# A change to a kernel

A Trainium2 kernel in raw Bass. Each change is traced through the code before it is run; then its result is given, and at the end why.

## The inputs

From the reference program:

~~~python
D_MODEL = 1024
BATCH = 1
SEQ = 256
DEPTH = 1
DEC_BATCH = 8
DEC_SEQ = 8
PAST_LEN = 2048
PAGE_SIZE = 128
D_MIX = D_MODEL
D_CONV = D_MIX // 2
D_HGRN = D_MIX - D_CONV
CONV_WIDTH = 3
CONV_GROUPS = 8
HGRN_EXPAND = 128
HGRN_HEADS = D_HGRN // HGRN_EXPAND
DK = HGRN_EXPAND
DV = D_HGRN // HGRN_HEADS
CHUNK = 64
N_EXPERTS = 32
TOP_K = 4
D_FF = D_MODEL
SWIGLU_LIMIT = 7.0
SWIGLU_ALPHA = 1.702
EPS = 1e-6
D_PROJ = 3 * D_CONV + 4 * D_HGRN
kernel_name = "hybrid_shortconv_hgrn2_moe_step"
_drawn_inputs = setup_inputs
def setup_inputs(seed: int = 0) -> dict:
    key = jax.random.key(seed)
    ks = jax.random.split(key, 24)
    nrm = lambda k, s, sc: jax.random.normal(k, s, jnp.float32) * sc
    return {
        "x_prompt": nrm(ks[0], (BATCH, SEQ, D_MODEL), 1.0),
        "x_sample": nrm(ks[1], (DEC_BATCH, DEC_SEQ, D_MODEL), 1.0),
        "state_conv": nrm(ks[2], (DEPTH, DEC_BATCH, CONV_WIDTH - 1, D_CONV), 1.0),
        "state_hgrn": nrm(ks[3], (DEPTH, DEC_BATCH, HGRN_HEADS, DK, DV), 0.3),
        "lb_logits": nrm(ks[4], (DEPTH + 1, D_HGRN), 0.5),
        "norm_mix_w": 1.0 + nrm(ks[5], (DEPTH, D_MODEL), 0.02),
        "w_in": nrm(ks[6], (DEPTH, D_MODEL, D_PROJ), D_MODEL ** -0.5),
        "conv_w": nrm(ks[7], (DEPTH, CONV_WIDTH, D_CONV), CONV_WIDTH ** -0.5),
        "conv_b": nrm(ks[8], (DEPTH, D_CONV), 0.01),
        "gnorm_w": 1.0 + nrm(ks[9], (DEPTH, D_HGRN), 0.02),
        "w_out": nrm(ks[10], (DEPTH, D_MIX, D_MODEL), D_MIX ** -0.5),
        "norm_ffn_w": 1.0 + nrm(ks[11], (DEPTH, D_MODEL), 0.02),
        "router_w": nrm(ks[12], (DEPTH, D_MODEL, N_EXPERTS), D_MODEL ** -0.5),
        "router_b": nrm(ks[13], (DEPTH, N_EXPERTS), 0.01),
        "w_gate": nrm(ks[14], (DEPTH, N_EXPERTS, D_MODEL, D_FF), D_MODEL ** -0.5),
        "b_gate": nrm(ks[15], (DEPTH, N_EXPERTS, D_FF), 0.01),
        "w_up": nrm(ks[16], (DEPTH, N_EXPERTS, D_MODEL, D_FF), D_MODEL ** -0.5),
        "b_up": nrm(ks[17], (DEPTH, N_EXPERTS, D_FF), 0.01),
        "w_down": nrm(ks[18], (DEPTH, N_EXPERTS, D_FF, D_MODEL), D_FF ** -0.5),
        "b_down": nrm(ks[19], (DEPTH, N_EXPERTS, D_MODEL), 0.01),
        "final_norm_w": 1.0 + nrm(ks[20], (D_MODEL,), 0.02),
    }
def setup_inputs(seed=0):
    import zlib
    import numpy as np
    out = dict(_drawn_inputs(seed))
    spreads = {}
    factors = {'b_gate': 8.0, 'b_up': 22.028, 'b_down': 8.0, 'final_norm_w': 8.622}
    for name, (base, spread) in spreads.items():
        noise = np.random.default_rng([zlib.crc32(name.encode()), seed]).standard_normal(out[name].shape)
        drawn = base * np.exp(spread * noise) if base else spread * noise
        out[name] = __import__('jax').numpy.asarray(drawn.astype(out[name].dtype))
    for name, factor in factors.items():
        out[name] = (out[name] * factor).astype(out[name].dtype)
    return out
~~~

## The kernel

This version passes the check below. Parts that the changes do not touch are left out, as marked.

~~~python
import concourse.bass as bass
from concourse import mybir
from contextlib import ExitStack
def hybrid_shortconv_hgrn2_moe_step(nc, A):
    f32, bf16, u8 = mybir.dt.float32, mybir.dt.bfloat16, mybir.dt.uint8
    i32, u32 = mybir.dt.int32, mybir.dt.uint32
    ALU, ACT, AX = mybir.AluOpType, mybir.ActivationFunctionType, mybir.AxisListType
    D = 1024
    KT = D // 128
    NP, NSEQ, LS = 256, 8, 8
    NT = NP + NSEQ * LS
    TOK = [(0, 128), (128, 128), (256, 64)]
    NH = 4
    E = 32
    SLOTS = 64
    ROUNDS = NT // SLOTS
    HALF = D // 2
    WIDE = [D, D, HALF]
# ... lines 19 to 21 left out
    NR = 16
    W_CHUNK = {"f": (2, 8), "q": (4, 6), "i": (6, 10), "g": (8, 12), "cg": (10, 2), "vc": (12, 4), "bg": (14, 0)}
    L_S0, L_BIAS, L_WOUT, L_EXP = 0, 18, 20, 24
    LPE = 12
    PER_BODY = 4
    BODIES = E // PER_BODY
# ... lines 28 to 33 stand in the diff
    UNITS = ([("f", h) for h in range(NH)] + [("q", h) for h in range(NH)]
             + [("i", c, b) for c in range(2) for b in range(2)] + [("i", 0, 2)] + [("g", h) for h in range(NH)]
             + [("cg", c) for c in range(NH)] + [("vc", c) for c in range(NH)] + [("bg", c) for c in range(NH)])
    UIDX = {u: n for n, u in enumerate(UNITS)}
# ... lines 38 to 43 left out
    for n, u in enumerate(UNITS):
# ... lines 45 to 50 left out
    LAST = [0, 6, 3]
# ... lines 52 to 56 left out
    with ctx:
        def sb(name, shape, dt=f32):
            return ctx.enter_context(nc.sbuf_tensor(name, shape, dt))
        def sem(name):
            return ctx.enter_context(nc.semaphore(name))
        ring = sb("ring", [128, NR, 2048])
        x = sb("x", [128, 2 * D + HALF])
        R1 = sb("R1", [128, 5120])
        R2 = sb("R2", [128, 2560])
        R3 = sb("R3", [128, 4608])
        R4 = sb("R4", [128, 2632])
        def view(region, at, pattern=None, **kw):
            n = 1
            for v in kw.pop("shape"):
                n *= v
            ap = region[:, at:at + n]
            return ap.rearrange(pattern, **kw) if pattern else ap
        xb = [x[:, 0:D], x[:, D:2 * D], x[:, 2 * D:2 * D + HALF]]
        hT = view(R1, 0, "p (k t) -> p k t", shape=(8, NT), k=8)
        qP = view(R1, 2560, "p (h t) -> p h t", shape=(4, NT), h=4)
        kS = view(R1, 3840, "p (h t) -> p h t", shape=(4, NT), h=4)
        vSel = [view(R1, at, "p (b d) -> p b d", shape=(4, 128), b=4) for at in (2560, 3072)]
        h2p = R1[:, 0:4608].bitcast(bf16).rearrange("p (s b d) -> p s b d", s=3, b=3)
        yout = view(R1, 0, "p (b d) -> p b d", shape=(3, D), b=3)
        junk2 = view(R1, 3072, shape=(D,))
        mixT = view(R2, 0, "p (k t) -> p k t", shape=(8, NT), k=8)
# ... lines 83 to 89 stand in the diff
        v = view(R3, 3072, "p (b d) -> p b d", shape=(3, 512), b=3)
        xs = [view(R1, 2560, shape=(D,)), view(R1, 3584, shape=(D,)), view(R2, 0, shape=(HALF,))]
        histRows = view(R3, 3072, shape=(512,))
        maskIn = view(R3, 3584, "p (l t) -> p l t", shape=(NLEV, 128), l=NLEV)
        h2f = view(R3, 0, "p (b d) -> p b d", shape=(2, D), b=2)
        kTok = view(R3, 1280, "p (n d) -> p n d", shape=(10, 128), n=10)
        stP = view(R3, 0, "p (h d) -> p h d", shape=(4, 128), h=4)
        tailT = view(R3, 4096, shape=(512,))
        x2T = view(R3, 3072, "p (k t) -> p k t", shape=(8, 128), k=8)
        ga, gs, gu, gt, xgs, xgT, hidT, yrest, hid = [view(R3, 512 * n, shape=(512,)) for n in range(9)]
        ysb = R1[:, 4608:5120].bitcast(bf16).rearrange("p (s d) -> p s d", s=2)
        ysb = [ysb[:, 0, :], ysb[:, 1, :], R4[:, 2240:2496].bitcast(bf16)]
        cv = view(R4, 0, "p (c t) -> p c t", shape=(4, NT), c=4)
        u = view(R4, 1280, "p (c t) -> p c t", shape=(4, NT + 2 + 2 * NSEQ), c=4)
        junk = view(R4, 0, shape=(D,))
        bias3 = R4[:, 0:1536].bitcast(bf16).rearrange("p (m d) -> p m d", m=3)
        oh = view(R4, 1536, "p (b k e) -> p b k e", shape=(3, TOPK, E), b=3, k=TOPK)
        PT = R4[:, 1920:1920 + NT].bitcast(bf16).rearrange("p (n t) -> p n t", n=2)
        consts = sb("consts", [128, 128 * 4 + 34 + 8 + 8 + 32])
        ident, tri, ones, iota2 = [consts[:, 128 * n:128 * n + 128] for n in range(4)]
# ... lines 110 to 121 left out
        rw = sb("rw", [128, 8, E])
        rb = sb("rb", [128, E])
# ... lines 124 to 130 left out
        st = sb("st", [128, 24])
        f8 = sb("f8", [128, 4, NSEQ])
        lg = sb("lg", [128, 3, E])
# ... lines 134 to 136 left out
        comb = sb("comb", [128, 3, E + 1])
        sel = sb("sel", [128, 3, E], bf16)
        posm = sb("posm", [128, 3, E + 1])
        cmax = sb("cmax", [128, 1])
        roundsT = sb("rounds", [128, 1], i32)
        P = sb("P", [128, 4, 2 * SLOTS], bf16)
        eh = sb("eh", [128, 2, SLOTS], bf16)
        ps = ctx.enter_context(nc.psum_tensor("ps", [128, 8, 512], f32))
# ... lines 145 to 150 stand in the diff
        s0In, biasIn, fnwIn = sem("s0_in"), sem("bias_in"), sem("fnw_in")
        s0Out, stOut, tailOut, yOut = sem("s0_out"), sem("state_out"), sem("tail_out"), sem("y_out")
        parMM, histMM, xTMM, projMM, levMM, oMM = sem("par_mm"), sem("hist_mm"), sem("xT_mm"), sem("proj_mm"), sem("lev_mm"), sem("o_mm")
        s0qMM, s0qOut = sem("s0q_mm"), sem("s0q_out")
        ssMM, kTokMM, stPMM, stSMM, tailMM = sem("ss_mm"), sem("ktok_mm"), sem("stp_mm"), sem("sts_mm"), sem("tail_mm")
        woutMM, x2TMM, lgMM, posMM = sem("wout_mm"), sem("x2T_mm"), sem("lg_mm"), sem("pos_mm")
        wUsed = sem("w_used")
# ... lines 158 to 164 left out
        sigDone, xgOut, gtOut, hidTOut = sem("sig_done"), sem("xg_out"), sem("gt_out"), sem("hidT_out")
# ... lines 166 to 175 left out
        posShift, zeroed, moeDone, finDone, normed = sem("pos_shift"), sem("zeroed"), sem("moe_done"), sem("fin_done"), sem("normed")
        lastMM = sem("last_mm")
        yHigh, yRest, yMid, yLow = sem("y_high"), sem("y_rest"), sem("y_mid"), sem("y_low")
        aloneP, aloneV, aloneT = sem("alone_pool"), sem("alone_dve"), sem("alone_pe")
# ... lines 180 to 186 stand in the diff
        w_out = A["w_out"][0].rearrange("(k p) n -> p k n", p=128)
        w_exp = [A[n][0].rearrange("e (p j) n -> e p (j n)", j=8) for n in ("w_gate", "w_up", "w_down")]
        b_exp = [A[n][0] for n in ("b_gate", "b_up", "b_down")]
        s0 = ring[:, L_S0:L_S0 + 2, :].rearrange("p s (n d) -> p (s n) d", d=128)
        s0v = s0.rearrange("p (b h) d -> p b h d", h=NH)
        biasRaw = ring[:, L_BIAS % NR:L_BIAS % NR + 2, :].rearrange("p s n -> p (s n)")
        def slot_k(L, cols):
            return ring[:, L % NR, :].rearrange("p (k n) -> p k n", n=cols)
# ... lines 195 to 198 left out
        START = 1
        def bank(h):
            return 2 + 2 * (h % 2) + h // 2
        def credit(eng, *sems):
            for s in sems:
                eng.sem_inc(s, START)
        def count_of_rounds(eng):
            return eng.value_load(roundsT[0:1, :], min_val=1, max_val=ROUNDS)
        def further_rounds(eng, one_round, close_round=lambda r: None, rounds=None):
            rounds = count_of_rounds(eng) if rounds is None else rounds
# ... lines 209 to 222 left out
        def _(sp):
            def load_matrix(e, m, s):
                sp.dma_start(ring[:, s:s + 4, :].rearrange("p s n -> p (s n)"), w_exp[m][e]).then_inc(ringIn[s], 16)
            def load_half(e, m, s, half, arrived):
# ... lines 227 to 234 stand in the diff
                sp.dma_start(xb[b], A["x_prompt"][0, t0:t0 + n, :]).then_inc(xIn[b], 16)
            sp.dma_start(ident, A["consts"][:, 0:128]).then_inc(identIn, 16)
            xs_in = A["x_sample"].rearrange("s t d -> (s t) d")
            for half in range(2):
                sp.dma_start(xb[2][64 * half:64 * half + 64], xs_in[:, HALF * half:HALF * half + HALF]).then_inc(xIn[2], 16)
            sp.dma_start(consts[:, 128:], A["consts"][:, 128:]).then_inc(constIn, 16)
# ... lines 241 to 244 left out
            sp.dma_start(s0, A["state_hgrn"][0].rearrange("b h k v -> k (b h) v")).then_inc(s0In, 16)
# ... lines 246 to 248 left out
            sp.wait_ge(projMM, load_done(L_BIAS + 1 - NR))
            for m in range(3):
                for part in range(4):
                    sp.dma_start(biasRaw[32 * part:32 * part + 32, D * m:D * m + D], b_exp[m]).then_inc(biasIn, 16)
            for c in range(4):
                sp.wait_ge(projMM, load_done(L_WOUT + c - NR))
                sp.dma_start(slot_k(L_WOUT + c, D), w_out[:, 2 * c:2 * c + 2, :]).then_inc(ringIn[(L_WOUT + c) % NR], 16)
# ... lines 256 to 279 stand in the diff
            sp.sem_inc(endIn, 16)
            def body(first, it, halves=False, ends=False):
# ... lines 282 to 289 stand in the diff
                            load_quarter(e, m, s, 2, lateIn[s // 4])
                            sp.wait_ge(wUsed, used(4))
                            load_quarter(e, m, s, 3, endIn)
                        else:
                            sp.wait_ge(wUsed, used(4))
                            load_half(e, m, s, 1, lateIn[s // 4])
                    else:
# ... lines 297 to 305 stand in the diff
                body(0, it)
            for n in range(BODIES - FINE, BODIES):
                body(0, n, halves=True, ends=n == BODIES - 1)
            sp.wait_ge(roundsDone, 1)
            def all_loads(r):
                with sp.Fori(0, BODIES) as it:
                    body(r * (LPE * E), it)
            further_rounds(sp, all_loads)
            yp = A["y_prompt"][0].rearrange("(b p) d -> b p d", p=128)
            ys = A["y_sample"].rearrange("s t d -> (s t) d")
            for b in range(2):
                sp.wait_ge(finDone, b + 1)
                sp.dma_start(yp[b], yout[:, b, :]).then_inc(yOut, 16)
            sp.wait_ge(finDone, 3)
            for half in range(2):
                sp.dma_start(ys[:, HALF * half:HALF * half + HALF], yout[64 * half:64 * half + 64, 2, 0:HALF]).then_inc(yOut, 16)
# ... lines 322 to 326 left out
        def _(pool):
            credit(pool, ehDone)
            pool.wait_ge(xIn[2], 32)
            pool.dma_start(rw[:], A["router_w"][0].rearrange("(k p) e -> p k e", p=128)).then_inc(routerIn, 16)
            pool.dma_start(rb[:], A["router_b"][0].partition_broadcast(128)).then_inc(routerIn, 16)
            pool.wait_ge(s0qMM, 2)
            pool.wait_ge(f8Out, 1)
            for h in range(NH):
                pool.tensor_tensor(s0v[:, :, h, :], s0v[:, :, h, :], f8[:, h, :].unsqueeze(2).broadcast_to([128, 8, 128]),
                                   ALU.mult).then_inc(s0Scaled, 1)
            pool.wait_ge(oMM, NH)
            for p in range(2):
                pool.tensor_tensor(vSel[p], v[:, 2, 128 * p:128 * p + 128].unsqueeze(1).broadcast_to([128, 4, 128]),
                                   seqMask[:, 0:4].unsqueeze(2).broadcast_to([128, 4, 128]), ALU.mult).then_inc(vSelDone, 1)
            pool.wait_ge(stSOut, NH)
            pool.dma_start(A["new_hgrn_sample"][0].rearrange("b h k v -> k (b h) v"), s0).then_inc(s0Out, 16)
            for n in range(2):
                pool.wait_ge(unitOut[n], UNITS_OF[n])
            pool.tensor_copy(tail[:, :, 0:2], u[:, :, NP:NP + 2])
# ... lines 346 to 355 stand in the diff
            pool.wait_ge(tailIn, 1)
            def one_round(r):
                pool.wait_ge(ehDone, r * (E + 1) + START)
                pool.wait_ge(wUsed, r * (LPE * E) + START)
                pick(slice(0, 1), 0)
                with pool.Fori(0, BODIES) as it:
                    for j in range(PER_BODY):
                        pool.wait_ge(wUsed, r * (LPE * E) + (it * (LPE * PER_BODY) + LPE * j) + START)
                        pick(bass.ds(it * PER_BODY + (j + 1), 1), (j + 1) % 2)
# ... lines 365 to 368 left out
        def _(act):
            credit(act, sigDone, xgOut, gtOut, hidTOut, yHigh, yMid)
            act.dma_start(parRows[:], A["par_rows"]).then_inc(parIn, 16)
            act.dma_start(histRows[0:16, :], A["state_conv"][0].rearrange("b w c -> (b w) c")).then_inc(histIn, 16)
            act.wait_ge(epsOut, 1)
            act.activation(st[:, 22:23], epsT[:], ACT.Sqrt).then_inc(warm, 1)
            for b in range(3):
# ... lines 376 to 378 left out
                act.activation(junk[:, 0:WIDE[b]], xb[b], ACT.Square, accum_out=st[:, b:b + 1]).then_inc(ssqDone, 1)
                if b < 2:
                    act.wait_ge(ssqDone, b + 1)
                    total = st[:, b:b + 1]
                else:
                    act.wait_ge(foldMM, 1)
                    total = ps[:, 7, 0:1]
                act.activation(st[:, 3 + b:4 + b], total, ACT.Sqrt, bias=epsT[:], scale=1.0 / D).then_inc(rootDone, 1)
            act.dma_start(maskIn, A["lev_mask"]).then_inc(maskInSem, 16)
# ... lines 388 to 435 left out
            act.dma_start(A["new_hgrn_prompt"][0, 0].rearrange("h k v -> k h v"), stP).then_inc(stOut, 16)
# ... lines 437 to 439 left out
            act.activation(b3, biasRaw[:, 0:3 * D], ACT.Copy).then_inc(biasPart, 1)
            act.wait_ge(biasRest, 1)
            act.activation(b3[64:128], biasRaw[64:128, 0:3 * D], ACT.Copy).then_inc(biasPart, 1)
            act.wait_ge(biasRest, 2)
            act.activation(b3[96:128], biasRaw[96:128, 0:3 * D], ACT.Copy).then_inc(biasDone, 1)
            act.wait_ge(stOut, 16)
            def square2(b):
# ... lines 447 to 449 left out
                act.activation(h2f[:, b % 2, 0:WIDE[b]], xb[b], ACT.Square, accum_out=st[:, 9 + b:10 + b]).then_inc(ssq2Done, 1)
            def root2(b):
                if b < 2:
                    act.wait_ge(ssq2Done, b + 1)
                    total = st[:, 9 + b:10 + b]
                else:
                    act.wait_ge(foldMM, 2)
                    total = ps[:, 4, 0:1]
                act.activation(st[:, 12 + b:13 + b], total, ACT.Sqrt, bias=epsT[:], scale=1.0 / D).then_inc(root2Done, 1)
            def part(b, p):
                act.wait_ge(resid if p else normed, b + 1)
                act.activation(h2p[:, p, b, 0:WIDE[b]], h2f[:, b % 2, 0:WIDE[b]], ACT.Copy).then_inc(partDone, 1)
# ... lines 462 to 464 left out
            def bring_table(func, n):
                act.wait_ge(warm, n)
                act.activation(st[:, 22:23], epsT[:], func).then_inc(warm, 1)
# ... lines 468 to 483 left out
            act.dma_start(A["new_conv_prompt"][0, 0], tailT[0:2, :]).then_inc(tailOut, 16)
            act.dma_start(A["new_conv_sample"][0].rearrange("b w c -> (b w) c"), tailT[2:18, :]).then_inc(tailOut, 16)
            def one_round(r):
# ... lines 487 to 491 left out
                def keep_slots(m, scattered, par):
                    act.wait_ge(gtMM, m + 1 + START)
                    act.wait_ge(scatMM, scattered + START)
                    act.activation(PT[:, par, :], ps[:, 5, 0:NT], ACT.Copy).then_inc(gtOut, 1)
# ... lines 496 to 501 left out
                with act.Fori(0, BODIES) as it:
                    for j in range(PER_BODY):
                        e = e0 + (it * PER_BODY + j)
                        m = p0 + (it * PER_BODY + (j + 1))
# ... lines 506 to 510 left out
                        act.wait_ge(wUsed, e * LPE + START)
                        act.activation(hidT, ps[:, 4, :], ACT.Copy).then_inc(hidTOut, 1)
                        keep_slots(m, e * 3 + 3, (j + 1) % 2)
                        act.wait_ge(wUsed, e * LPE + LPE + START)
# ... lines 515 to 522 left out
            for b in range(3):
                act.wait_ge(moeDone, b + 1)
                if b:
                    act.wait_ge(finSq, b)
                act.activation(junk2[:, 0:WIDE[b]], xb[b], ACT.Square, accum_out=st[:, b:b + 1]).then_inc(finSq, 1)
                if b < 2:
                    act.wait_ge(finSq, b + 1)
# ... lines 530 to 536 stand in the diff
            count = {}
            def did(ins, s=step):
                ins.then_inc(s, 1)
                count[s.name] = count.get(s.name, 0) + 1
                return s, count[s.name]
# ... lines 542 to 545 left out
            TT, TS, STT = dve.tensor_tensor, dve.tensor_scalar, dve.scalar_tensor_tensor
# ... lines 547 to 554 left out
            def scale_rows(b):
                dve.wait_ge(rootDone, b + 1)
                need(did(dve.reciprocal(st[:, 6 + b:7 + b], st[:, 3 + b:4 + b])))
                TS(xs[b], xb[b], st[:, 6 + b:7 + b], None, ALU.mult).then_inc(scaleDone, 1)
            LB, CW, CB, GN, NM, NF, NG = 0, 8, 20, 24, 28, 36, 44
            def norm_columns(b):
                t0, n = TOK[b]
                dve.wait_ge(xTMM, b + 1)
                if b < 2:
                    TT(hT[:, :, t0:t0 + n], ps[:, 2 + 2 * b:4 + 2 * b, :].rearrange("p a (k t) -> p (a k) t", t=128),
                       par[:, NM:NM + 8].unsqueeze(2).broadcast_to([128, 8, n]), ALU.mult).then_inc(hTOut, 1)
# ... lines 566 to 706 left out
            TT(biasRaw[64:128, 0:3 * D], biasRaw[64:128, 0:3 * D], b3[64:128], ALU.subtract).then_inc(biasRest, 1)
            dve.wait_ge(biasPart, 2)
            dve.wait_ge(biasRest, 1)
            TT(biasRaw[96:128, 0:3 * D], biasRaw[96:128, 0:3 * D], b3[96:128], ALU.subtract).then_inc(biasRest, 1)
            WB = [0, 2, 4]
            def add_mixer(b):
                dve.wait_ge(woutMM, b + 1)
                mixed = ps[:, WB[b]:WB[b] + 2, :].rearrange("p a n -> p (a n)") if b < 2 else ps[:, WB[b], :]
                TT(xb[b], xb[b], mixed, ALU.add).then_inc(x2Done, 1)
# ... lines 716 to 724 left out
            def norm_rows(b):
# ... lines 726 to 728 left out
                TS(h2f[:, b % 2, 0:WIDE[b]], xb[b], st[:, 15 + b:16 + b], None, ALU.mult).then_inc(normed, 1)
            def remainder(b, p):
                hf = h2f[:, b % 2, 0:WIDE[b]]
                dve.wait_ge(partDone, 2 * b + 1 + p)
                if p == 0:
                    dve.wait_ge(normed, b + 1)
                    TT(hf, hf, h2p[:, 0, b, 0:WIDE[b]], ALU.subtract).then_inc(resid, 1)
                else:
                    dve.wait_ge(resid, b + 1)
                    TT(h2p[:, 2, b, 0:WIDE[b]], hf, h2p[:, 1, b, 0:WIDE[b]], ALU.subtract).then_inc(h2Parts, 1)
# ... lines 739 to 799 left out
            def one_round(r):
# ... lines 801 to 815 left out
                def add_rows(m0, e, par):
                    dve.wait_ge(gatesDone, m0 + START)
                    for b in range(3):
# ... lines 819 to 821 left out
                        STT(xb[b], rows, gates[:, par, b:b + 1], xb[b], ALU.mult, ALU.add).then_inc(accDone, 1)
# ... lines 823 to 848 left out
                with dve.Fori(0, BODIES) as it:
                    for j in range(PER_BODY):
                        e = e0 + (it * PER_BODY + j)
                        m = p0 + (it * PER_BODY + (j + 1))
                        prepare(m, bass.ds(it * PER_BODY + (j + 1), 1))
                        add_rows(p0 + (it * PER_BODY + j), e, (j + 1) % 2)
                        dve.wait_ge(wUsed, e * LPE + 4 + START)
# ... lines 856 to 859 left out
                        dve.wait_ge(wUsed, e * LPE + 8 + START)
# ... lines 861 to 864 left out
                        STT(hid, gu, 1.0, gt, ALU.add, ALU.mult).then_inc(hidDone, 1)
                        dve.wait_ge(accDone, e * 3 + 3 + START)
                        keep_gates(m, bass.ds(it * PER_BODY + (j + 1), 1), (j + 1) % 2)
                        gathered(m)
                        split_rows(e)
                dve.wait_ge(prep, p0 + (E + 1) + START)
                dve.sem_inc(aloneV, 1)
                TS(posm[:], posm[:], -float(SLOTS), None, ALU.add).then_inc(posShift, 1)
                dve.wait_ge(accDone, (e0 + E) * 3 + START)
                dve.wait_ge(xgTOut, (r + 1) * (E + 1) + START)
                dve.sem_inc(aloneV, 1)
# ... lines 876 to 891 stand in the diff
        def _(pe):
            MM, TR = pe.matmul, pe.transpose
            credit(pe, wUsed, xgMM, gtMM, xgTMM, hidTMM, scatMM)
            def keep_busy(n):
                for _ in range(n):
                    MM(ps[:, 1, :], busy[:, 0:128], busy[:, 128:640], start=True, stop=True)
# ... lines 898 to 903 left out
            def sum_halves(column, out):
                for half in range(2):
                    ins = MM(out[64 * half:64 * half + 64], fold[:], column, start=True, stop=True)
                return ins
            for b in range(3):
                if b == 2:
                    pe.wait_ge(ssqDone, 3)
                    pe.wait_ge(foldOut, 1)
                    sum_halves(st[:, 2:3], ps[:, 7, 0:1]).then_inc(foldMM, 1)
                    keep_busy(1)
                pe.wait_ge(scaleDone, b + 1)
                for k in range(WIDE[b] // 128):
# ... lines 916 to 925 left out
            for item in SCHED:
                kind = item[0]
                if item in UIDX:
# ... lines 929 to 932 left out
                    if kind == "i":
# ... lines 934 to 936 left out
                        pe.wait_ge(ringIn[L % NR], ring_value(L))
# ... lines 938 to 945 left out
                    else:
                        L, half = l0 + item[1] // 2, item[1] % 2
                        pe.wait_ge(ringIn[L % NR], ring_value(L))
# ... lines 949 to 1014 left out
                elif kind == "ss":
# ... lines 1016 to 1019 left out
                    MM(ps[:, 6 + h % 2, 0:NT], ones, sc[:, h, 0:NT], start=True, stop=True).then_inc(ssMM, 1)
# ... lines 1021 to 1032 left out
                elif kind == "stp":
                    pe.wait_ge(kTokOut, 1)
                    pe.wait_ge(mixDone, NH)
                    for h in range(NH):
                        for b in range(2):
                            ins = MM(ps[:, 6, 128 * h:128 * h + 128], kTok[:, 2 * h + b, :], v[:, b, 128 * h:128 * h + 128],
                                     start=(b == 0), stop=(b == 1))
                    ins.then_inc(stPMM, 1)
                elif kind == "sts":
# ... lines 1042 to 1045 left out
                    for n in range(4):
                        rows = slice(32 * n, 32 * n + 32)
                        ins = MM(ps[:, 2 + n, :], kTok[rows, 8 + p, :], vSel[p][rows].rearrange("p b d -> p (b d)"),
# ... lines 1049 to 1055 left out
            def wout(b, k_tiles):
                t0, n = TOK[b]
                for k in k_tiles:
                    L = L_WOUT + k // 2
                    w = slot_k(L, D)[:, k % 2, :]
                    if b == 0 and k % 2 == 0:
                        pe.wait_ge(ringIn[L % NR], ring_value(L))
# ... lines 1063 to 1068 stand in the diff
                pe.wait_ge(x2Done, b + 1)
                if b:
                    pe.wait_ge(x2TOut, b)
                for k in range(WIDE[b] // 128):
                    ins = TR(ps[:, 6 + k // 4, 128 * (k % 4):128 * (k % 4) + 128], xb[b][:, 128 * k:128 * k + 128], ident)
                ins.then_inc(x2TMM, 1)
            def logits(b):
                t0, n = TOK[b]
                pe.wait_ge(x2TOut, b + 1)
                pe.wait_ge(rwOut, 1)
                for k in range(KT):
                    for at in range(0, 128, n):
                        ins = MM(ps[at:at + n, LGB[b], E * b:E * b + E], x2T[:, k, 0:n], rw[:, k, :], start=(k == 0), stop=(k == KT - 1))
                ins.then_inc(lgMM, 1)
            def positions(b):
# ... lines 1084 to 1087 left out
                for a in range(b):
                    MM(ps[:, 5, 128 + E * b:128 + E * b + E], onesb[:], sel[:, a, :], start=(a == 0), stop=False)
                for at in range(0, 128, n):
                    ins = MM(ps[at:at + n, 5, 128 + E * b:128 + E * b + E], trib[0:n, 0:n], sel[0:n, b, :], start=(b == 0), stop=True)
                if b == 2:
                    for a, (_, na) in enumerate(TOK):
                        ins = MM(ps[:, 5, 256:256 + E], onesb[0:na, :], sel[0:na, a, :], start=(a == 0), stop=(a == 2))
# ... lines 1095 to 1099 left out
            def gather_block(b):
                pe.wait_ge(h2Parts, b + 1)
                for part in range(3):
                    for half in range(2):
                        to = ps[64 * half:64 * half + 64, 3, :]
# ... lines 1105 to 1136 left out
            sum_halves(st[:, 11:12], ps[:, 4, 0:1]).then_inc(foldMM, 1)
# ... lines 1138 to 1144 left out
            def one_round(r):
# ... lines 1146 to 1153 left out
                def turn_gates(m):
                    pe.wait_ge(roundsDone, 1)
                    pe.wait_ge(prep, m + 1 + START)
                    pe.wait_ge(gtOut, m + START)
                    for b, (t0, n) in enumerate(TOK):
                        ins = MM(ps[:, 5, t0:t0 + n], P[0:n, b, :], identb[0:n, 0:n], start=True, stop=True)
# ... lines 1160 to 1165 left out
                def scatter(b, e, par):
                    t0, n = TOK[b]
                    pe.wait_ge(accDone, e * 3 + b + START)
                    if n == 64:
                        pe.sem_inc(aloneT, 1)
                    for part in range(3):
                        for half in range(2):
                            to = ps[:, 6 + half, :] if b < 2 else ps[64 * half:64 * half + 64, 6, :]
                            ins = MM(to, PT[64 * half:64 * half + 64, par, t0:t0 + n],
                                     ysb[part][64 * half:64 * half + 64, :], start=(part == 0), stop=(part == 2))
                    ins.then_inc(scatMM, 1)
                def product(mat, bank, lhs, e, it, j, between=(), operand=None):
                    shape, cols = (in_fours, half_of) if mat < 2 else (lambda ap: ap, lambda ap, half: ap[:, 512 * half:512 * half + 512])
                    for half in range(2):
                        MM(shape(ps[64 * half:64 * half + 64, bank, :]), eh[:, j % 2, :], cols(bias3[:, mat, :], half),
                           start=True, stop=False)
                    if operand:
                        pe.wait_ge(*operand)
                    for k in range(KT):
# ... lines 1185 to 1199 stand in the diff
                        if k % 2:
                            ins.then_inc(wUsed, 1)
                            if k // 2 < len(between):
                                between[k // 2]()
# ... lines 1204 to 1214 left out
                with pe.Fori(0, BODIES) as it:
                    for j in range(PER_BODY):
                        e = e0 + (it * PER_BODY + j)
                        m0 = p0 + (it * PER_BODY + j)
                        m = p0 + (it * PER_BODY + (j + 1))
                        def scatter_before(b, e=e, m0=m0, j=j):
                            if b == 0:
                                pe.wait_ge(yLow, e + START)
                                pe.wait_ge(yMid, e + START)
                                pe.wait_ge(gtOut, m0 + START)
# ... lines 1225 to 1228 left out
                        product(0, 0, half_c(xgT), e, it, j, [lambda: None] + [lambda b=b: scatter_before(b) for b in range(3)])
                        pe.wait_ge(uDone, e + START)
                        product(1, 1, half_c(xgT), e, it, j)
                        gather(m)
                        pe.wait_ge(hidDone, e + 1 + START)
                        pe.wait_ge(hidTOut, e + START)
# ... lines 1235 to 1240 left out
                        product(2, 2, half_c(hidT), e, it, j, operand=(hidTOut, e + 1 + START))
            def close_round(r):
                p0, e0 = r * (E + 1), r * E
                pe.wait_ge(yMid, e0 + E + START)
                pe.wait_ge(yLow, e0 + E + START)
                pe.wait_ge(accDone, (e0 + E) * 3 + START)
# ... lines 1247 to 1252 stand in the diff
            pe.wait_ge(accDone, E * 3 + START)
            pe.wait_ge(xgTOut, (E + 1) + START)
            pe.wait_ge(gtOut, (E + 1) + START)
            for part, ready in enumerate((yHigh, yMid, yLow)):
                pe.wait_ge(ready, E + START)
                for b, (t0, n) in enumerate(TOK):
                    for half in range(2):
                        to = ps[:, LAST[b] + half, :] if b < 2 else ps[64 * half:64 * half + 64, LAST[b], :]
                        ins = MM(to, PT[64 * half:64 * half + 64, 1, t0:t0 + n],
# ... lines 1262 to 1269 stand in the diff
_OUT = [("y_prompt", (1, 256, 1024)), ("y_sample", (8, 8, 1024)), ("new_conv_prompt", (1, 1, 2, 512)),
        ("new_hgrn_prompt", (1, 1, 4, 128, 128)), ("new_conv_sample", (1, 8, 2, 512)),
        ("new_hgrn_sample", (1, 8, 4, 128, 128))]
def _constants():
# ... lines 1274 to 1277 left out
    parts = [np.eye(128), p[:, None] < p[None], np.ones((128, 128)), np.broadcast_to(slots, (128, 128)), pick,
# ... lines 1279 to 1296 left out
    for n, shape in _OUT:
# ... lines 1298 to 1301 left out
~~~

## The check

Each version is built for the chip and then run in the instruction-level simulator with its race detector on. The run must end, and the outputs must be finite and agree with the reference within bounds. A version can fail by a data race, a semaphore race, a deadlock, NaN or inf, wrong values, a read of memory that it has not written, or a refusal by the build. The simulator fills memory that was never written with NaN and refuses most reads of bytes that still belong to an earlier tile.

## Change 1, to the kernel above

~~~diff
--- before.py
+++ after.py
@@ -28,6 +28,7 @@
     MPB = 3 * PER_BODY
     FINE = 2
     FIRST = 4
+    WOUT_MATRIX = 3
     def ring_value(L):
         special = (L_S0, L_S0 + 1, L_S0 + NR, L_S0 + NR + 1, L_BIAS, L_BIAS + 1)
         return 16 * sum(1 for q in range(L % NR, L + 1, NR) if q not in special)
@@ -83,7 +84,8 @@
         fdec = view(R2, 0, "p (h t) -> p h t", shape=(4, NT), h=4)
         q = view(R2, 1280, "p (h t) -> p h t", shape=(4, NT), h=4)
         s0qS = view(R2, 1280, "p (a d) -> p a d", shape=(2, 128), a=2)
-        fnw = [view(R2, 0, shape=(D,)), view(R2, 0, shape=(D,)), view(R2, D, shape=(HALF,))]
+        extra = view(R2, 0, shape=(2 * D,))
+        fnwRow = view(R2, 2 * D, shape=(HALF,))
         g = view(R3, 0, "p (h t) -> p h t", shape=(4, NT), h=4)
         sc = view(R3, 1280, "p (h t) -> p h t", shape=(4, 448), h=4)
         busy = R3[:, 1280:1600].bitcast(bf16)
@@ -145,6 +147,7 @@
         ringIn = [sem(f"ring_in{s}") for s in range(NR)]
         lateIn = [sem(f"late_in{g}") for g in range(4)]
         endIn = sem("end_in")
+        earlyIn, woutUsed = sem("early_in"), sem("wout_used")
         startIn = [sem(f"start_in{n}") for n in range(2)]
         xIn = [sem(f"x_in{b}") for b in range(3)]
         constIn, maskInSem, parIn, routerIn, histIn = sem("const_in"), sem("mask_in"), sem("par_in"), sem("router_in"), sem("hist_in")
@@ -180,7 +183,7 @@
         warm = sem("warm")
         busyOut = sem("busy_out")
         identIn, foldOut, foldMM, finFoldMM, earlyP = sem("ident_in"), sem("fold_out"), sem("fold_mm"), sem("fin_fold_mm"), sem("early_p")
-        rwOut = sem("rw_out")
+        rwOut, fnwMM = sem("rw_out"), sem("fnw_mm")
         vSelDone, s0Scaled, tailIn, biasDone, biasPart, biasRest, ehDone = (sem("vsel_done"), sem("s0_scaled"), sem("tail_in"),
                                                                   sem("bias_done"), sem("bias_part"), sem("bias_rest"), sem("eh_done"))
         w_in = A["w_in"][0].rearrange("(k p) n -> p k n", p=128)
@@ -227,8 +230,14 @@
                 at = 2 * half
                 sp.dma_start(ring[:, s + at:s + at + 2, :].rearrange("p s n -> p (s n)"),
                              w_exp[m][e, :, 4 * D * half:4 * D * half + 4 * D]).then_inc(arrived, 16)
-            def load_quarter(e, m, s, n, arrived):
-                sp.dma_start(ring[:, s + n, :], w_exp[m][e, :, 2 * D * n:2 * D * n + 2 * D]).then_inc(arrived, 16)
+            def load_quarter(e, m, s, n, arrived, at=None):
+                to = ring[:, s + (n if at is None else at), :]
+                sp.dma_start(to, w_exp[m][e, :, 2 * D * n:2 * D * n + 2 * D]).then_inc(arrived, 16)
+            def load_extra(e, m, arrived):
+                sp.dma_start(extra, w_exp[m][e, :, 0:2 * D]).then_inc(arrived, 16)
+            def load_rest(e, m, s, n0, n, arrived):
+                sp.dma_start(ring[:, s + n0 - 1:s + n0 - 1 + n, :].rearrange("p s n -> p (s n)"),
+                             w_exp[m][e, :, 2 * D * n0:2 * D * (n0 + n)]).then_inc(arrived, 16)
             def load_in(L, col):
                 sp.dma_start(slot_k(L, 256), w_in[:, :, 256 * col:256 * col + 256]).then_inc(ringIn[L % NR], 16)
             for b, (t0, n) in enumerate(TOK[:2]):
@@ -256,24 +265,29 @@
             for i in range(MPB):
                 L = L_EXP + 4 * i
                 s, e, m = L % NR, i // 3, i % 3
-                if i < 4:
+                if i == WOUT_MATRIX:
+                    for n in range(4):
+                        sp.wait_ge(*((woutUsed, n + 1) if n < 3 else (woutMM, 3)))
+                        load_quarter(e, m, s, n, ringIn[s] if n == 3 else earlyIn)
+                    sp.sem_inc(lateIn[s // 4], 16)
+                elif i < 4:
                     for before in range(L - NR, L - NR + 4):
                         if before in (L_S0 + NR, L_S0 + NR + 1):
                             sp.wait_ge(s0Out, 16)
                         elif before in (L_BIAS, L_BIAS + 1):
                             sp.wait_ge(biasDone, 1)
-                        elif before < NR:
+                        else:
                             sp.wait_ge(projMM, load_done(before))
-                        else:
-                            sp.wait_ge(woutMM, 3)
                     load_matrix(e, m, s)
                     sp.sem_inc(lateIn[s // 4], 16)
                 elif i == FIRST:
-                    for n, arrived in enumerate((ringIn[s], startIn[0], lateIn[s // 4], startIn[1])):
+                    sp.wait_ge(woutMM, 3)
+                    load_extra(e, m, startIn[0])
+                    for n, arrived in enumerate((ringIn[s], lateIn[s // 4], startIn[1])):
                         sp.wait_ge(wUsed, n + 1 + START)
-                        load_quarter(e, m, s, n, arrived)
+                        load_quarter(e, m, s, n + 1, arrived, n)
                 else:
-                    sp.wait_ge(wUsed, 4 * (i - 4) + 2 + START)
+                    sp.wait_ge(wUsed, 4 * (i - 4) + (3 if i == FIRST + 4 else 2) + START)
                     load_half(e, m, s, 0, ringIn[s])
                     sp.wait_ge(wUsed, 4 * (i - 4) + 4 + START)
                     load_half(e, m, s, 1, lateIn[s // 4])
@@ -282,8 +296,20 @@
                 for i in range(MPB):
                     s, e, m = (L_EXP + 4 * i) % NR, it * PER_BODY + i // 3, i % 3
                     used = lambda n: (first + 4 * (i - 4) + n) + it * (LPE * PER_BODY) + START
-                    if halves:
-                        sp.wait_ge(wUsed, used(2))
+                    if i == FIRST:
+                        load_extra(e, m, startIn[0])
+                        if halves:
+                            sp.wait_ge(wUsed, used(1))
+                            load_rest(e, m, s, 1, 1, ringIn[s])
+                            sp.wait_ge(wUsed, used(3))
+                            load_rest(e, m, s, 2, 2, lateIn[s // 4])
+                        else:
+                            sp.wait_ge(wUsed, used(3))
+                            load_rest(e, m, s, 1, 3, ringIn[s])
+                            sp.sem_inc(lateIn[s // 4], 16)
+                        sp.sem_inc(startIn[1], 16)
+                    elif halves:
+                        sp.wait_ge(wUsed, used(3 if i == FIRST + 4 else 2))
                         load_half(e, m, s, 0, ringIn[s])
                         if ends and i == MPB - 1:
                             sp.wait_ge(wUsed, used(3))
@@ -297,9 +323,6 @@
                         sp.wait_ge(wUsed, used(4))
                         load_matrix(e, m, s)
                         sp.sem_inc(lateIn[s // 4], 16)
-                    if i == FIRST:
-                        for arrived in startIn:
-                            sp.sem_inc(arrived, 16)
                 if not ends:
                     sp.sem_inc(endIn, 16)
             with sp.Fori(1, BODIES - FINE) as it:
@@ -346,10 +369,9 @@
             pool.tensor_copy(tail[:, :, 2:18].rearrange("p c (s w) -> p c s w", w=2),
                              u[:, :, NP + 2:].rearrange("p c (s w) -> p c s w", w=10)[:, :, :, 8:10]).then_inc(tailIn, 1)
             pool.wait_ge(woutMM, 3)
-            pool.dma_start(fnw[0], A["final_norm_w"].partition_broadcast(128)).then_inc(fnwIn, 16)
             for half in range(2):
                 w = A["final_norm_w"][HALF * half:HALF * half + HALF]
-                pool.dma_start(fnw[2][64 * half:64 * half + 64], w.partition_broadcast(64)).then_inc(fnwIn, 16)
+                pool.dma_start(fnwRow[32 * half:32 * half + 1, :], w.unsqueeze(0)).then_inc(fnwIn, 16)
             def pick(value, par):
                 pool.sem_inc(aloneP, 1)
                 pool.tensor_copy(eh[:, par, :], expCol[:, value].broadcast_to([128, SLOTS])).then_inc(ehDone, 1)
@@ -530,7 +552,7 @@
                     total = st[:, b:b + 1]
                 else:
                     act.wait_ge(finFoldMM, 1)
-                    total = ps[:, 5, 0:1]
+                    total = ps[:, 7, 0:1]
                 act.activation(st[:, 3 + b:4 + b], total, ACT.Sqrt, bias=epsT[:], scale=1.0 / D).then_inc(finRoot, 1)
         @block.vector
         def _(dve):
@@ -876,16 +898,17 @@
             rounds = []
             one_round(0)
             further_rounds(dve, one_round, rounds=rounds[0])
-            dve.wait_ge(fnwIn, 48)
             def final_scale(b):
                 dve.wait_ge(finRoot, b + 1)
                 need(did(dve.reciprocal(st[:, 6 + b:7 + b], st[:, 3 + b:4 + b])))
-                STT(yout[:, b, 0:WIDE[b]], xb[b], st[:, 6 + b:7 + b], fnw[b], ALU.mult, ALU.mult).then_inc(finDone, 1)
+                weight = ps[:, 4:6, :].rearrange("p a n -> p (a n)") if b < 2 else ps[:, 2, :]
+                STT(yout[:, b, 0:WIDE[b]], xb[b], st[:, 6 + b:7 + b], weight, ALU.mult, ALU.mult).then_inc(finDone, 1)
             for b in range(3):
                 dve.wait_ge(lastMM, b + 1)
                 rows = ps[:, LAST[b]:LAST[b] + 2, :].rearrange("p a n -> p (a n)") if b < 2 else ps[:, LAST[b], :]
                 STT(xb[b], rows, gates[:, 1, b:b + 1], xb[b], ALU.mult, ALU.add).then_inc(moeDone, 1)
             dve.wait_ge(moeDone, 3)
+            dve.wait_ge(fnwMM, 1)
             for b in range(3):
                 final_scale(b)
         @block.tensor
@@ -1063,6 +1086,8 @@
                     for half in range(2):
                         dst = ps[0:n, 2 * b + half, :] if b < 2 else ps[64 * half:64 * half + 64, 4, :]
                         ins = MM(dst, mixT[:, k, t0:t0 + n], w[:, 512 * half:512 * half + 512], start=(k == 0), stop=(k == KT - 1))
+                    if b == 2 and k in (1, 3, 5):
+                        ins.then_inc(woutUsed, 1)
                 if k == KT - 1:
                     ins.then_inc(woutMM, 1)
             def turn_x2(b):
@@ -1185,15 +1210,20 @@
                         n = LPE * j + 4 * mat + k // 2
                         s = (L_EXP + n) % NR
                         i = 3 * j + mat
-                        if k == 0:
+                        if k == 0 and i == FIRST:
+                            pe.wait_ge(startIn[0], (r * BODIES + it) * 16 + 16)
+                        if k == 2 and i == FIRST:
+                            pe.wait_ge(ringIn[s - 1], (r * BODIES + it) * (16 * PER_BODY * LPE // NR) + ring_value(L_EXP + n - 1))
+                        if k == 0 and i != FIRST:
                             pe.wait_ge(ringIn[s], (r * BODIES + it) * (16 * PER_BODY * LPE // NR) + ring_value(L_EXP + n))
                         if k == 4:
                             pe.wait_ge(lateIn[s // 4], (r * BODIES + it) * (16 * MPB // 4) + 16 * (i // 4) + 16)
-                        if k in (2, 6) and i == FIRST:
-                            pe.wait_ge(startIn[k // 4], (r * BODIES + it) * 16 + 16)
+                        if k == 6 and i == FIRST:
+                            pe.wait_ge(startIn[1], (r * BODIES + it) * 16 + 16)
                         if k == 6 and i == MPB - 1:
                             pe.wait_ge(endIn, (r * BODIES + it) * 16 + 16)
-                        w = ring[:, s, D * (k % 2):D * (k % 2) + D]
+                        home = ring[:, s, :] if i != FIRST else extra if k < 2 else ring[:, (s - 1) % NR, :]
+                        w = home[:, D * (k % 2):D * (k % 2) + D]
                         for half in range(2):
                             ins = MM(shape(ps[64 * half:64 * half + 64, bank, :]), lhs(k), cols(w, half),
                                      start=False, stop=(k == KT - 1))
@@ -1247,6 +1277,7 @@
                 pe.wait_ge(xgTOut, p0 + (E + 1) + START)
                 pe.wait_ge(gtOut, p0 + (E + 1) + START)
                 pe.sem_inc(aloneT, 1)
+            pe.wait_ge(earlyIn, 48)
             one_round(0)
             pe.wait_ge(roundsDone, 1)
             further_rounds(pe, one_round, close_round)
@@ -1262,8 +1293,17 @@
                                  ysb[part][64 * half:64 * half + 64, :], start=(part == 0), stop=(part == 2))
                     if part == 2:
                         ins.then_inc(lastMM, 1)
+            pe.wait_ge(fnwIn, 32)
+            pe.wait_ge(hidTOut, E + START)
+            pe.wait_ge(gtOut, (E + 1) + START)
+            for half in range(2):
+                row = fnwRow[32 * half:32 * half + 1, :]
+                one = ones[32 * half:32 * half + 1, :]
+                MM(ps[:, 4 + half, :], one, row, start=True, stop=True)
+                ins = MM(ps[64 * half:64 * half + 64, 2, :], one[:, 0:64], row, start=True, stop=True)
+            ins.then_inc(fnwMM, 1)
             pe.wait_ge(finSq, 3)
-            sum_halves(st[:, 2:3], ps[:, 5, 0:1]).then_inc(finFoldMM, 1)
+            sum_halves(st[:, 2:3], ps[:, 7, 0:1]).then_inc(finFoldMM, 1)
 _IN = ["x_prompt", "x_sample", "state_conv", "state_hgrn", "w_in", "w_out", "router_w", "router_b", "w_gate", "b_gate",
        "w_up", "b_up", "w_down", "b_down", "final_norm_w"]
 _ROWS = ["lb_logits", "conv_w", "conv_b", "gnorm_w", "norm_mix_w", "norm_ffn_w"]
~~~

### Trace

1. The hunks, in order.
   - `WOUT_MATRIX = 3` is new.
   - `fnw` views go; `extra = R2[:, 0:2048]` and `fnwRow = R2[:, 2048:2560]` come.
   - Semaphores `earlyIn`, `woutUsed`, `fnwMM` are added.
   - `load_quarter` gains `at`; `load_extra` and `load_rest` are new.
   - First-body loads change: matrix 3 comes in quarters behind `woutUsed`; matrix 4 has quarter 0 in `extra` and quarters 1..3 in slots s..s+2; matrix 8's first half waits for 3 uses.
   - `body` gets the same layout for `FIRST`; the old `startIn` increments go.
   - Pool loads two one-row weights instead of three broadcasts.
   - The ACT final total is read from bank 7.
   - DVE final scale takes its weight from banks 4, 5 and 2 after `fnwMM`.
   - `wout` increments `woutUsed`; `product` gets new waits and `home`; PE waits on `earlyIn`; PE makes the weight broadcast at the end.

2. Is R2 free for `extra` and `fnwRow`? `mixT` is `view(R2, 0, ... shape=(8, NT))`, 8*320 = 2560 columns, exactly all of R2. Its last reader among the printed lines is `wout`. SP has `sp.wait_ge(woutMM, 3)` before `load_extra`, and Pool waits the same before its DMAs. TensorE matmuls complete in program order, so the third `woutMM` covers every read of `mixT`. The older tenants `fdec`, `q`, `s0qS` and `xs[2]` lie under `mixT`. Columns 0:2048 and 2048:2560 are disjoint. Nothing printed uses R2 after that.

3. Matrix 3, i=3: L=36, s=4, slots 4..7, which held `L_WOUT`+0..3 = 20..23. Slot 4+n holds k tiles 2n and 2n+1. `if b == 2 and k in (1, 3, 5): ins.then_inc(woutUsed, 1)` fires after the slot's last use by b=2, and k=7 gives `woutMM`. Have b=0 and b=1 already read that slot? The calls of `wout` are left out. The weight wait sits under `b == 0`, and `add_mixer(b)` takes `woutMM` b+1 in order, so b=0 is meant to lead. In-order PE then makes b=2 the last reader. No printed line contradicts it.

4. Arrival of matrix 3: quarters 0..2 give `earlyIn` 48 and quarter 3 gives `ringIn[4]`. `ring_value(36)` counts q=4, 20, 36, which is 48, matching three loads. PE waits `earlyIn` for the full 48 before `one_round(0)`, and k=0 waits `ringIn[4]`. Could three DMAs on one semaphore mislead? The wait is for their whole sum, so partial counts cannot pass. `lateIn[1]` is incremented at once by SP, but k=4 stands behind both other waits.

5. Can the `earlyIn` wait hang? SP reaches matrix 3 after `projMM`, `s0Out` and `biasDone` for matrices 0..2 (slots 16..19 are the special ones, 8..15 fall to `else`). None of these needs `one_round` on PE, and `woutUsed` and `woutMM` come from PE before that wait. There is no cycle.

6. Matrix 4, first body: i=4, s=8. The earlier tenant is matrix 0. Quarter n+1 goes to slot 8+n after `wUsed >= n+1+START`, so quarter n of matrix 0 has been consumed (credit 1, one increment per odd k). PE at n=16: k=0 waits `startIn[0]` 16. k=2 has s=9, waits `ringIn[8]` with `ring_value(40)` and reads slot 8. k=4 has s=10, waits `lateIn[2]` 32 and reads slot 9. k=6 waits `startIn[1]` 16 and reads slot 10. Each quarter matches its arrival semaphore.

7. Matrix 8 overwrites slots 8, 9 first. These now hold quarters 1 and 2 of matrix 4, the second and third uses. The wait is 4*4+3 = 19 plus START, precisely the third use. The second half takes slots 10, 11 after 20. In `body`, the half path uses `used(3)` for i=8 and the full path uses `used(4)`. Both suffice.

8. Body it=1: `load_extra` has no wait of its own. Is `extra` still being read? SP has just passed i=3, whose last wait is `used(4)` = 4*(3-4)+4+48+START = 49. All 48 uses of body 0, matrix 4 among them, are complete. The removed protection is supplied by that queue position: SP executes waits in order. The half bodies 6 and 7 also end i=3 on `used(4)`, and further rounds add `r*384`.

9. `load_rest` bounds: `(s, 1, 3)` writes slots 8..10 from columns 2048:8192 after `used(3)`, matrix 0's quarters 0..2. In the half bodies, `(1, 1)` writes slot 8 after `used(1)` and `(2, 2)` writes slots 9, 10 after `used(3)`. Quarter 3 arrives with `lateIn[2]`, waited at k=4 before the k=6 read. Could `lateIn[2]` for matrix 4 mix with matrix 0's DMA? `used(3)` implies PE passed matrix 0's k=4 wait, so the earlier count is complete. Per body, `startIn` gets 16 on each semaphore, as the waits demand.

10. Weight broadcast: `one` is [1,128] and `row` is [1,512], both starting at partition 0 or 32, so the row tiles agree. Outputs are 512 fp32, one bank. In bank 2 the two halves write partitions 0..63 and 64..127 from different row tiles. Does that collide? The Trainium skill's PSUM page measures the error for row tiles within one bank and quadrant, and gives different quadrants as independent for two engines and for accumulation groups; these quadrants differ. `start=True` clears only `has_written` bits, not data, and half 0 is already finished, so half 0 survives. Rows 0 and 32 were both loaded; `fnwIn` reaches exactly 32. K=1 products with ones give the weight itself.

11. Are banks 4, 5 and 2 drained? Bank 4: `hidTOut` E+START follows the last ACT copy. Bank 5: `gtOut` (E+1)+START follows the last PT copy. Bank 2 (down product): the loop before waited `yHigh`, `yMid`, `yLow` at E+START, which follow the splitting of the last product. Its split lines are partly left out, but the rest fed to `yMid` must have read bank 2. `LAST` uses banks 0/1, 6/7 and 3, so there is no overlap with the live last scatter.

12. Bank 7 for the final fold: b=1 of the last scatter uses banks 6 and 7, read by DVE before `moeDone` 2. PE waits `finSq` 3, which ACT gives after `moeDone` 3. ACT reads bank 7 after `finFoldMM` while DVE reads 4, 5 or 2: different banks.

13. `STT` has one PSUM tensor, one SBUF tensor and a [P,1] scalar, legal by the one-PSUM-input rule. DVE waits `fnwMM` itself, so dropping `fnwIn` 48 loses nothing. PE reaches the broadcast after `lastMM` and before `finSq`, so neither waits on the other.

14. Weighing: the riskiest access is the unguarded `load_extra` in `body`. It is closed by `sp.wait_ge(wUsed, used(4))` of i=3. The unseen `wout` call order and bank 2 split leave some doubt, yet every printed count agrees. The forecast is a pass.

Verdict before the run: it passes the check (chance of passing: 84 in 100).

### Result

The version passed the check. It also gave the right result on a Trainium2 chip.

## Why change 1 passed

A near version failed with a data race:

~~~text
RaceCondition: Single-core race (core 0)
WRITE(ring) without proper synchronization with prior op READ(ring) which is PE instruction #749, but this WRITE is only synchronized with PE instructions through #748. The current op is SDMA packets on HWDGE queue of SP (qSPDynamicHW) engines 0,1,2,3,4,5,6,7,8,9,10,11,12,13,14,15 (#54 on engine 0).
Prior Instruction I-3502 :  PE Matmult wait:S[late_in2]>=R[PE_tmp_3280] out=[dt.float32@ps_set+512:[[4096, 64], [1, 512]]] in=[dt.float32@ring_set+18432:[[32768, 128], [8, 128], [1, 4]], dt.float32@R3_set+2624:[[4608, 128], [1, 64]]] start_tensor_calc=False stop_tensor_calc=False tile_size=(128, 64) tile_position=(0, 0) 
[cut]
~~~

From that version to this one (the hunks that bear on the fault; one other is left out):

~~~diff
--- before.py
+++ after.py
@@ -283,10 +283,10 @@
                 elif i == FIRST:
                     sp.wait_ge(woutMM, 3)
-                    load_extra(e, m, ringIn[s])
-                    for n, arrived in enumerate((startIn[0], lateIn[s // 4], startIn[1])):
+                    load_extra(e, m, startIn[0])
+                    for n, arrived in enumerate((ringIn[s], lateIn[s // 4], startIn[1])):
                         sp.wait_ge(wUsed, n + 1 + START)
                         load_quarter(e, m, s, n + 1, arrived, n)
                 else:
-                    sp.wait_ge(wUsed, 4 * (i - 4) + 2 + START)
+                    sp.wait_ge(wUsed, 4 * (i - 4) + (3 if i == FIRST + 4 else 2) + START)
                     load_half(e, m, s, 0, ringIn[s])
                     sp.wait_ge(wUsed, 4 * (i - 4) + 4 + START)
@@ -298,17 +298,17 @@
                     used = lambda n: (first + 4 * (i - 4) + n) + it * (LPE * PER_BODY) + START
                     if i == FIRST:
-                        load_extra(e, m, ringIn[s])
+                        load_extra(e, m, startIn[0])
                         if halves:
                             sp.wait_ge(wUsed, used(1))
-                            load_rest(e, m, s, 1, 1, startIn[0])
+                            load_rest(e, m, s, 1, 1, ringIn[s])
                             sp.wait_ge(wUsed, used(3))
                             load_rest(e, m, s, 2, 2, lateIn[s // 4])
                         else:
                             sp.wait_ge(wUsed, used(3))
-                            load_rest(e, m, s, 1, 3, startIn[0])
+                            load_rest(e, m, s, 1, 3, ringIn[s])
                             sp.sem_inc(lateIn[s // 4], 16)
                         sp.sem_inc(startIn[1], 16)
                     elif halves:
-                        sp.wait_ge(wUsed, used(2))
+                        sp.wait_ge(wUsed, used(3 if i == FIRST + 4 else 2))
                         load_half(e, m, s, 0, ringIn[s])
                         if ends and i == MPB - 1:
~~~

The tight place is the reuse of matrix 4's ring slots. With quarter 0 in `extra`, slots 8, 9 and 10 hold quarters 1, 2 and 3, so matrix 8's first half, which overwrites slots 8 and 9, must follow the third use of matrix 4, not the second. `sp.wait_ge(wUsed, 4 * (i - 4) + (3 if i == FIRST + 4 else 2) + START)` and `used(3 if i == FIRST + 4 else 2)` say so.

The near version waited for 2. Its message shows it: the prior read is at `ring_set+18432`, which is 9 × 2048, slot 9, behind a wait on `late_in2`, the k=4 wait. The read is PE instruction #749, and the write "is only synchronized with PE instructions through #748". The message does not name the write's line, but the read is matrix 4's (bank 1 at `ps_set+512`, slot 9), and matrix 8's first half is the only printed load into slot 9 that waited for just two uses of matrix 4. Of the two changed waits it came from the first-body one: the half bodies start only after 24 experts, far beyond PE instruction #749.

The other difference moves `ringIn[s]` from `extra` to the DMA that fills slot 8, with PE waiting `ringIn[s - 1]` at k=2. The message does not speak to that part. The rule for these ring slots, overwrite only after the last reader's increment, comes from the code and the message.

The trace in hindsight. The forecast was right. Step 7 decided it: matrix 4's slots 8 and 9 carry its second and third uses, and 4·4+3 = 19 plus START is the third; the near version's message confirms that place. Step 8 closes `load_extra` correctly: 4·(3−4)+4+48+1 = 49, one START above body 0's 48 uses. Step 6's slots and values recount: `ring_value(40)` is 48, from loads 8, 24 and 40, none of them special; the step gave no number. No step's conclusion is false; the "slots 16..19" of step 5 are load numbers, which lie in slots 0..3. Steps 3 and 11 rested on left-out lines, the calls of `wout` and the splits that read bank 2; the pass settles both for the simulator. Step 14 named `load_extra` as riskiest, while the near failure lay in step 7's place.

To carry over. When part of a matrix moves to a side buffer and the rest shifts down in its ring slots, recount which use last reads each slot and check the next load's wait against that count.
